# A change to a kernel

A Trainium2 kernel in Tile. Each change is traced through the code before it is run; then its result is given, and at the end why.

## The inputs

From the reference program:

~~~python
D_MODEL = 1024
BATCH = 1
SEQ = 256
DEPTH = 1
POOL_WINDOWS = (2, 4, 8, 16)
N_POOL_GROUPS = len(POOL_WINDOWS)
POOL_GROUP_DIM = D_MODEL // 8
POOL_WIDTH = N_POOL_GROUPS * POOL_GROUP_DIM
SSD_WIDTH = D_MODEL
SSD_HEAD_DIM = 64
SSD_HEADS = SSD_WIDTH // SSD_HEAD_DIM
SSD_GROUPS = 2
HEADS_PER_GROUP = SSD_HEADS // SSD_GROUPS
SSD_STATE = 128
SSD_CONV = 4
SSD_CHUNK = 128
CONV_DIM = SSD_WIDTH + 2 * SSD_GROUPS * SSD_STATE
MIX_WIDTH = POOL_WIDTH + SSD_WIDTH
IN_PROJ_DIM = POOL_WIDTH + SSD_WIDTH + CONV_DIM + SSD_HEADS
PEER_HEADS = 8
PEER_TOPK = 16
N_KEYS = 128
N_EXPERTS = N_KEYS * N_KEYS
D_KEY = 256
PEER_BLOCK = 128
N_MOD = 6
EPS = 1e-6
CHUNK = 64
LRU_WIDTH = D_MODEL
LRU_HEADS = 8
LRU_HEAD_DIM = LRU_WIDTH // LRU_HEADS
LRU_CONV = 4
LRU_C = 8.0
CONV_WIDTH = D_MODEL
CONV_GROUPS = 8
CONV_K = 3
N_BRANCHES = 2
IN_COLS = 2 * LRU_WIDTH + 3 * CONV_WIDTH + N_BRANCHES * D_MODEL
PEER_NKEYS = 128
PEER_N = PEER_NKEYS * PEER_NKEYS
PEER_DKEY = 256
def setup_inputs(seed=0):
    out = dict(first_inputs(seed))
    for name, value in second_inputs(seed + 1).items():
        if name != "x":
            out[name + "_2"] = value
    return out
def setup_inputs(seed=0):
    import zlib
    import numpy as np
    out = dict(_drawn_inputs(seed))
    spreads = {}
    factors = {'norm_mix': 2.856,
     'norm_ffn': 3.074,
     'pool_b': 3.633,
     'conv_b': 3.037,
     'ssd_norm': 3.465,
     'conv_a_b_2': 2.71,
     'b_a_2': 41.267,
     'b_x_2': 28.609,
     'final_g_2': 23.828,
     'd_skip': 19.202}
    for name, (base, spread) in spreads.items():
        noise = np.random.default_rng([zlib.crc32(name.encode()), seed]).standard_normal(out[name].shape)
        drawn = base * np.exp(spread * noise) if base else spread * noise
        out[name] = __import__('jax').numpy.asarray(drawn.astype(out[name].dtype))
    for name, factor in factors.items():
        out[name] = (out[name] * factor).astype(out[name].dtype)
    return out
~~~

## The kernel

This version passes the check below. Parts that the changes do not touch are left out, as marked.

~~~python
import numpy as _np
import concourse.bass as bass
import concourse.bacc as _bacc
import concourse.tile as _tile
from concourse import mybir as _mybir
from concourse.bass_utils import run_bass_kernel_spmd as _run
F32 = _mybir.dt.float32
F32R = _mybir.dt.float32r
F16 = _mybir.dt.float16
I32 = _mybir.dt.int32
U32 = _mybir.dt.uint32
AF = _mybir.ActivationFunctionType
ALU = _mybir.AluOpType
AX = _mybir.AxisListType
PSUM = bass.MemoryType.PSUM
T = 256
D = 1024
KT = 8
NK = 128
# ... lines 20 to 26 stand in the diff
SHARE = 4
LEAD = 12
TRAIL = 8
DRIP = 2.0
UP = 32768.0
RAW = 3
PREP = 2
NEG = -3.0e38
_VECS = [("c", 8), ("b_ada", 48), ("norm_mix", 8), ("norm_ffn", 8), ("pool_b", 4), ("pool_scale", 4),
         ("conv_w", 48), ("conv_b", 12), ("ssd_norm", 8), ("d_skip", 8), ("norm_final", 8),
         ("norm1", 8), ("conv_a_w", 32), ("conv_a_b", 8), ("b_a", 8), ("b_x", 8), ("lam", 8),
         ("conv_b_w", 24), ("norm2", 8), ("final", 8)]
_VOFF = {}
_n = 0
for _k, _w in _VECS:
    _VOFF[_k] = (_n, _w)
    _n += _w
NV = _n
class Net:
    def __init__(self, tc, a, out):
        self.tc, self.nc, self.a, self.out = tc, tc.nc, a, out
        self.items = []
        self.fetched = self.prepped = self.taken = 0
    def v(self, name, j=0, n=1):
        o, w = _VOFF[name]
        return self.vecs[:, o + j:o + j + n]
    def sbuf(self, name, bufs=1, side="left"):
        return self.tc.tile_pool(name=name, bufs=bufs, side=side, reuse_waits="tile")
    def psum(self, name, bufs):
        return self.tc.tile_pool(name=name, bufs=bufs, space=PSUM, reuse_waits="tile")
    def plan(self, key, index, eng=None, spare=False):
        self.items.append([key, index, eng, None, spare])
    def fetch_to(self, n):
        while self.fetched < min(n, len(self.items)):
            it = self.items[self.fetched]
            it[3] = self.stream.tile([128, KT, 128], F32, name="raw", bufs=RAW)
            self.nc.sync.dma_start(it[3], self.a[it[0]][it[1]])
            self.fetched += 1
    def high(self, n):
        it = self.items[n]
        if isinstance(it[3], tuple):
            return
        self.fetch_to(n + 1)
        if it[4]:
            hi, lo = self.extra
        else:
            hi = self.stream.tile([128, KT, 128], F32R, name="whi", bufs=3)
            lo = self.stream.tile([128, KT, 128], F32R, name="wlo", bufs=3)
        self.nc.scalar.copy(hi, it[3])
        it[3] = it[3], hi, lo
    def low(self, n):
        it = self.items[n]
        if len(it[3]) == 3:
            raw, hi, lo = it[3]
            (self.nc.gpsimd if it[2] == "pool" else self.nc.vector).tensor_sub(lo, raw, hi.bitcast(F32))
            it[3] = hi, lo
    def prep_to(self, n):
        while self.prepped < min(n, len(self.items)):
            self.high(self.prepped)
            self.low(self.prepped)
            self.prepped += 1
            self.fetch_to(self.prepped + RAW)
    def take(self, key, index, prep=PREP):
        n = self.taken
        it = self.items[n]
        assert it[:2] == [key, index], (it[:2], key, index)
        self.prep_to(n + prep + 1)
        self.taken += 1
        return it[3]
    def split(self, hi, lo, src):
        self.nc.scalar.copy(hi, src)
        self.nc.vector.tensor_sub(lo, src, hi.bitcast(F32))
    def product_steps(self, ps, key, index, xh, xl, clear=True, prep=PREP):
        nc = self.nc
        hi, lo = self.take(key, index, prep)
        for k in range(KT):
            nc.tensor.matmul(ps, hi[:, k], xh[:, k], start=k == 0 and clear, stop=False, skip_group_check=True)
            nc.tensor.matmul(ps, hi[:, k], xl[:, k], start=False, stop=False, skip_group_check=True)
            nc.tensor.matmul(ps, lo[:, k], xh[:, k], start=False, stop=k == KT - 1, skip_group_check=True)
            yield
    def product(self, ps, *args, **kw):
        for _ in self.product_steps(ps, *args, **kw):
            pass
        return ps
    def proj(self, key, index, xh, xl):
        return self.product(self.pp.tile([128, T], F32, name="mm"), key, index, xh, xl)
    def pair(self, ps, steps, xh, xl, prep=PREP):
        gens = [self.product_steps(ps[n], *steps[n], xh, xl, prep=prep - n) for n in range(2)]
        for k in range(KT):
            for g in gens:
                next(g)
            yield
        for g in gens:
            next(g, None)
    def rsqrt(self, y, v, t):
# ... lines 122 to 125 left out
        for _ in range(3):
# ... lines 127 to 149 left out
        ps = self.pm.tile([128, T], F32, name="sm")
        self.nc.tensor.matmul(ps, self.ones, dg.rearrange("p c t -> p (c t)"), start=True, stop=True)
        return ps
    def row(self, ps):
        self.nc.scalar.copy(self.rrow, ps)
        return self.rrow
    def square(self, x):
        sq = self.sqs.pop(0)
        self.sqs.append(sq)
# ... lines 159 to 161 left out
        self.acc_sq = (self.pm.tile([128, 2, w.shape[2]], F32, name="sm"), w)
        return self.acc_sq[0]
    def add_sum(self, sq, k):
        ps, w = self.acc_sq
# ... lines 166 to 174 left out
    def total_sum(self):
        ps = self.pm.tile([128, 2, 1], F32, name="sm")
# ... lines 177 to 179 left out
        self.sqs.append(self.total)
        return ps
    def norm_steps(self, x, r, g, shift, wk):
        nc = self.nc
        ts = {}
        for k in range(KT + 1):
            if k < KT:
                t = wk.tile([128, T], F32, name="nt", bufs=3)
                nc.vector.scalar_tensor_tensor(t, x[:, k], g[:, k:k + 1], r, op0=ALU.mult, op1=ALU.mult)
                if shift is None:
                    nc.scalar.copy(self.hh[:, k], t)
                else:
                    nc.scalar.activation(self.hh[:, k], t, AF.Identity, bias=shift[:, k:k + 1])
                ts[k] = t
            if k > 0:
                t, k = ts.pop(k - 1), k - 1
                if shift is not None:
                    nc.vector.scalar_tensor_tensor(self.hl[:, k], t, shift[:, k:k + 1], self.hh[:, k].bitcast(F32),
                                                   op0=ALU.add, op1=ALU.subtract)
                else:
                    nc.vector.tensor_sub(self.hl[:, k], t, self.hh[:, k].bitcast(F32))
            yield
    def lead_in(self, ps, steps, sums, n, at, then):
        both = self.pair(ps[:2], steps[:2], self.gh, self.gl)
        sums = sums()
        for _ in range(at):
# ... lines 206 to 209 left out
        for _ in both:
            pass
        for j in (2, 3):
            for k, _ in enumerate(self.product_steps(ps[j], *steps[j], self.gh, self.gl)):
# ... lines 214 to 225 left out
    def lead_split(self, k, g):
# ... lines 227 to 231 left out
        if k < KT:
            nc.scalar.mul(self.gh[:, k, :T], self.x[:, k], g[:, k:k + 1])
# ... lines 234 to 237 left out
    def silu_c(self, th):
        nc = self.nc
        nc.scalar.activation(th, self.crow, AF.Tanh, scale=0.5)
        nc.scalar.mul(self.crow, self.crow, 0.5)
# ... lines 242 to 245 left out
    def ada(self, j, pool=False):
        w = self.aw.pop(j)
# ... lines 248 to 255 left out
    def log1p_exp(self, out, e, shape, pool):
# ... lines 257 to 265 left out
        yield
        for d in (15, 13, 11, 9, 7, 5, 3):
            nc.vector.scalar_tensor_tensor(p, p, 1.0 / d, z2, op0=ALU.add, op1=ALU.mult)
            if d % 6 == 3:
                yield
        nc.vector.scalar_tensor_tensor(p, p, 1.0, z, op0=ALU.add, op1=ALU.mult)
        nc.vector.tensor_scalar(out, p, 2.0, None, op0=ALU.mult)
    def softplus(self, out, x, shape, pool):
        nc = self.nc
        m = pool.tile(shape, F32, name="sm", bufs=1)
# ... lines 276 to 278 left out
        yield
        yield from self.log1p_exp(m, e, shape, pool)
        nc.vector.scalar_tensor_tensor(out, x, 0.0, m, op0=ALU.max, op1=ALU.add)
    def conv(self, out, src, n, w, name, f, bias=None):
# ... lines 283 to 286 left out
        nc.scalar.activation(out, src, AF.Identity, scale=col(n - 1), bias=0.0 if bias is None else bias)
# ... lines 288 to 291 left out
    def plan_mixer1(self):
        for n, i in enumerate(self.M1):
# ... lines 294 to 298 left out
    def mixer1(self, constants):
        tc, nc, a = self.tc, self.nc, self.a
        with self.sbuf("m1") as m1, self.sbuf("w1", 2) as wk, self.psum("q1", 3) as self.pp, self.psum("p1", 3) as px:
# ... lines 302 to 307 left out
            with self.sbuf("early") as self.ap:
# ... lines 309 to 311 left out
                def load(n):
                    for _ in range(n):
                        if todo:
                            self.ada_load(todo.pop(0))
# ... lines 316 to 324 left out
                for b in range(2):
# ... lines 326 to 329 left out
                    nc.scalar.copy(self.crow[:, 512 * b:512 * b + 512], pc.rearrange("p a b -> p (a b)"))
# ... lines 331 to 336 left out
                def scaled(k):
# ... lines 338 to 342 left out
                    if k < 6:
                        nc.scalar.activation(self.hh[:, k], xs[:, k], AF.Identity, scale=g[:, k:k + 1],
                                             bias=m[:, k:k + 1])
                        nc.scalar.activation(h[k], xs[:, k], AF.Identity, scale=g[:, k:k + 1], bias=m[:, k:k + 1])
                    else:
                        nc.vector.tensor_scalar(h[k], xs[:, k], g[:, k:k + 1], m[:, k:k + 1], op0=ALU.mult,
                                                op1=ALU.add)
                        nc.scalar.copy(self.hh[:, k], h[k])
                def rest(k):
                    nc.vector.tensor_sub(self.hl[:, k], h.pop(k), self.hh[:, k].bitcast(F32))
# ... lines 353 to 356 left out
                first = [self.pp.tile([128, T], F32, name="mm") for _ in range(2)]
                both = self.pair(first, [("w_in", i) for i in self.M1[:2]], self.hh, self.hl, prep=1)
                for f in range(KT):
                    self.add_sum(self.square(self.x[:, f]), f)
                for k in range(KT):
# ... lines 362 to 379 left out
                    for f in rests.get(k, ()):
                        rest(f)
                    if k == 6:
                        for _ in range(5):
                            next(both)
                self.prep_to(3)
                for _ in both:
# ... lines 387 to 419 left out
            def time_steps(pd):
                dtr = m1.tile([16, T], F32, name="dtr")
                nc.scalar.copy(dtr, pd[:16])
                yield
                pt = px.tile([128, 2, 16], F32, name="aux")
                for c in range(2):
                    nc.tensor.transpose(pt[:, c], dtr[:, c * 128:c * 128 + 128], self.ident[:16, :16])
                dtx = m1.tile([128, 2, 16], F32, name="dtx")
                nc.vector.tensor_add(dtx, pt, v16[:, None, :16].to_broadcast([128, 2, 16]))
                yield from self.softplus(dtT, dtx, [128, 2, 16], m1)
                da = m1.tile([128, 2, 16], F32, name="da")
                nc.vector.tensor_mul(da, dtT, aneg[:, None, :].to_broadcast([128, 2, 16]))
                yield
                yield
# ... lines 434 to 439 left out
                nc.scalar.copy(asT, pb[:, :2])
                nc.scalar.copy(ah, pa.rearrange("p c t -> p (c t)"))
                yield
# ... lines 443 to 445 left out
                yield
            def b_rows():
# ... lines 448 to 450 left out
                nc.scalar.copy(Bt, pb)
            def scores():
                pc = px.tile([128, 2, 2, 128], F32, name="aux")
                for gi in range(2):
                    for c in range(2):
                        s = slice(c * 128, c * 128 + 128)
                        nc.tensor.matmul(pc[:, gi, c], bc[:, gi, s], bc[:, 2 + gi, s], start=True, stop=True)
                post.append(lambda: nc.vector.tensor_mul(
                    cbt.rearrange("p g c t -> p (g c) t"), pc.rearrange("p g c t -> p (g c) t"),
                    U[:, None, :].to_broadcast([128, 4, 128])))
            def steps_in(q):
                for c in range(2):
                    pt = px.tile([128, 4, 128], F32, name="aux")
                    for j in range(4):
                        nc.tensor.transpose(pt[:, j], xs[:, 4 * q + j, c * 128:c * 128 + 128], self.ident)
                    def scaled(c=c, pt=pt):
                        nc.vector.tensor_mul(xdt[:, c, 8 * q:8 * q + 8],
                                             pt.rearrange("p a (b e) -> p (a b) e", e=64),
                                             dtT[:, c, 8 * q:8 * q + 8, None].to_broadcast([128, 8, 64]))
                    post.append(scaled)
            xes = []
            def states_in(gi):
# ... lines 473 to 475 left out
                xes.append(xe)
            def states(gi):
                ph = px.tile([128, 512], F32, name="aux")
                nc.tensor.matmul(ph, Bt[:, gi], xes.pop().rearrange("p a b -> p (a b)"), start=True, stop=True)
                nc.scalar.copy(hT[:, gi], ph)
            mts, ces = {}, {}
            def decays(p):
# ... lines 483 to 489 left out
                for j in range(2):
                    for c in range(2):
                        nc.scalar.activation(mt[:, j, c], pr[:, j, c * 128:c * 128 + 128], AF.Relu, scale=-1.0,
                                             bias=asT[:, c, 2 * p + j:2 * p + j + 1])
# ... lines 494 to 500 left out
                post.append(scaled)
            def outputs(p):
                gi = p // 4
                py = px.tile([128, T], F32, name="aux")
                mt, ce = mts.pop(p), ces.pop(p)
                for b in range(2):
                    h = 2 * p + b
                    q = slice(64 * b, 64 * b + 64)
# ... lines 509 to 514 left out
                def gated():
                    y = wk.tile([128, T], F32, name="yo", bufs=4)
                    nc.vector.scalar_tensor_tensor(y, xs[:, p], self.v("d_skip", p), py, op0=ALU.mult, op1=ALU.add)
                    nc.vector.scalar_tensor_tensor(y, y, 0.5, zs.pop(p), op0=ALU.mult, op1=ALU.mult)
                    def parts():
                        self.add_square(y, p)
                        gn = self.v("ssd_norm", p)
                        nc.scalar.mul(yh[:, 4 + p], y, gn)
                        post.append(lambda: nc.vector.scalar_tensor_tensor(
                            yl[:, 4 + p], y, gn, yh[:, 4 + p].bitcast(F32), op0=ALU.mult, op1=ALU.subtract))
                    post.append(parts)
                post.append(gated)
            wins = (2, 4, 8, 16)
            pooled = []
            def pool_in(i, ps):
# ... lines 530 to 532 left out
                nc.scalar.copy(u[:, 16:], ps)
# ... lines 534 to 542 left out
                pooled.append((i, mx))
            def pool_out():
                gi, mx = pooled.pop(0)
# ... lines 546 to 550 left out
                def parts():
                    nc.scalar.copy(yh[:, gi], t)
                    post.append(lambda: nc.vector.tensor_sub(yl[:, gi], t, yh[:, gi].bitcast(F32)))
                post.append(parts)
            def evac(i, ps):
                if i >= 12:
                    acc = wk.tile([128, T], F32, name="cva", bufs=3)
                    self.conv(acc, ps, 4, hcw, "conv_w", i - 12, bias=hcw[:, 48 + i - 12:49 + i - 12])
                    dst = xs[:, i - 12] if i < 20 else bc[:, i - 20]
                    def silu():
                        th = wk.tile([128, T], F32, name="th")
                        nc.scalar.activation(th, acc, AF.Tanh)
                        post.append(lambda: nc.vector.scalar_tensor_tensor(dst, th, 1.0, acc, op0=ALU.add,
                                                                           op1=ALU.mult))
                    post.append(silu)
                elif i < 4:
                    pool_in(i, ps)
                else:
# ... lines 569 to 571 left out
                    post.append(lambda: nc.vector.scalar_tensor_tensor(zs[i - 4], th, 1.0, ps, op0=ALU.add,
                                                                       op1=ALU.mult))
            late = list(range(16, 28)) + list(range(32, 36)) + [j for k in range(28, 32) for j in (k, 8 + k)]
            lates = list(late)
            def load(n):
                for _ in range(n):
                    if late:
                        self.ada_load(late.pop(0))
# ... lines 580 to 588 left out
            times = time_steps(first[0])
            next(times)
            evac(self.M1[1], first[1])
            for n, i in list(enumerate(self.M1))[2:]:
                ps = self.proj("w_in", i, self.hh, self.hl)
                if n == 3:
                    load(2)
                if n < 13:
# ... lines 597 to 600 left out
                    self.high(self.prepped)
                    next(times, None)
                else:
                    catch_up()
                    self.high(self.prepped)
# ... lines 606 to 615 left out
                if n >= 5:
                    self.ada(lates.pop(0), n in (22, 24))
# ... lines 618 to 620 left out
            def out(f):
                q = ps[f] = self.pp.tile([128, 2, T], F32, name="mm")
                self.product(q[:, 0], "w_outs", f, yh[:, 4:], yl[:, 4:])
# ... lines 624 to 632 left out
            def residual(f):
# ... lines 634 to 639 left out
                def parts():
                    self.add_square(self.x[:, f], f)
                    nc.scalar.mul(self.gh[:, f, :T], self.x[:, f], self.g1[:, f:f + 1])
                    post.append(lambda: nc.vector.scalar_tensor_tensor(
                        self.gl[:, f, :T], self.x[:, f], self.g1[:, f:f + 1], self.gh[:, f, :T].bitcast(F32),
                        op0=ALU.mult, op1=ALU.subtract))
                post.append(parts)
            nf1 = m1.tile([128, KT], F32, name="nf1")
            def modulation(k, n):
                ks = slice(k, k + n)
# ... lines 650 to 653 left out
                nc.scalar.copy(self.gh[:, ks, T:], sh)
                nc.vector.tensor_sub(self.gl[:, ks, T:], sh, self.gh[:, ks, T:].bitcast(F32))
            def ada():
                self.ada(lates.pop(0))
# ... lines 658 to 661 left out
            for _ in range(KT - 2):
# ... lines 663 to 667 left out
            for _ in two:
# ... lines 669 to 694 left out
    def plan_mixer2(self):
        for n, i in enumerate(self.M2):
# ... lines 697 to 699 left out
    def mixer2(self, sums, g):
        tc, nc, a = self.tc, self.nc, self.a
        with self.sbuf("m2") as m2, self.sbuf("w2", 2) as wk, self.psum("q2", 4) as self.pp, \
# ... lines 703 to 712 left out
            def p(i):
                return self.proj("w_in2", i, self.hh, self.hl)
            lead = [px.tile([128, T], F32, name="aux") for _ in range(2)]
            lead += [self.pp.tile([128, T], F32, name="mm") for _ in range(2)]
            r, row = self.lead_in(lead, [("w_in2", 8 + f) for f in range(4)], sums, 1, 4, (2, 4))
            norm = self.norm_steps(self.x, row, g, None, wk)
            for _ in range(3):
                next(norm)
            two = [self.pp.tile([128, T], F32, name="mm") for _ in range(2)]
            for k, _ in enumerate(self.pair(two, [("w_in2", 12), ("w_in2", 13)], self.hh, self.hl, prep=1)):
# ... lines 723 to 739 left out
            def gates(f):
# ... lines 741 to 744 left out
                nc.scalar.activation(tr, pr[:, 0], AF.Tanh, scale=0.5, bias=hb[:, f:f + 1])
                nc.scalar.activation(ti, pr[:, 1], AF.Tanh, scale=0.5, bias=hb[:, 8 + f:9 + f])
                nc.scalar.activation(al[:, f], tr, AF.Exp, scale=nsp[:, f:f + 1], bias=nsp[:, f:f + 1])
                nc.scalar.activation(th[:, f], tr, AF.Tanh, scale=sp[:, f:f + 1], bias=sp[:, f:f + 1])
# ... lines 749 to 751 left out
            for f in range(8):
                self.conv(xc[:, f], p(f), 4, self.v("conv_a_w", 0, 32), "conv_a_w", f, bias=self.v("conv_a_b", f))
# ... lines 754 to 760 left out
            for f in range(8):
                vb, cv = w(), w()
                nc.scalar.copy(vb, p(16 + f))
                if f == 0:
                    gates(7)
                    self.high(self.prepped)
# ... lines 767 to 782 left out
            for f in range(8):
# ... lines 784 to 786 left out
                if f < 7:
                    self.high(self.prepped)
# ... lines 789 to 792 left out
    def top16(self, srcs, vals, idxs, pool, n):
# ... lines 794 to 801 left out
        def first():
            eight(srcs, slice(0, 8))
            for c in two:
                reps.append(pool.tile([128, n], F32, name=f"rep{n}", bufs=2))
                nc.vector.match_replace(out=reps[c], in_to_replace=vals[c][:, 0:8], in_values=srcs[c], imm_value=NEG)
        yield first
        yield lambda: eight(reps, slice(8, 16))
    def decode(self, rt, I, P, K, h):
# ... lines 810 to 813 left out
            nc.vector.tensor_copy(kf.rearrange("p a n -> p n a"), I[:, 2 * h:2 * h + 2].rearrange("p s c a -> p (s c) a"))
            pi = rt.tile([128, 2, 2, 16], I32, name="pi", bufs=2)
            nc.vector.tensor_scalar(pi[:, 0], P[:, :, h].bitcast(I32), 4, None, op0=ALU.arith_shift_right)
            nc.vector.tensor_scalar(pi[:, 1], P[:, :, h].bitcast(I32), 15, None, op0=ALU.bitwise_and)
            pf = rt.tile([128, 16, 4], F16, name="pf", bufs=2)
            nc.vector.tensor_copy(pf.rearrange("p j n -> p n j"), pi.rearrange("p s c j -> p (s c) j"))
            nc.vector.tensor_tensor(oh, pf[:, :, None, :].to_broadcast([128, 16, 16, 4]),
                                    self.iota4[:, None].to_broadcast([128, 16, 16, 4]), op=ALU.is_equal)
        yield positions
        yield lambda: nc.vector.tensor_mul(oh, oh, kf[:, None, :, :].to_broadcast([128, 16, 16, 4]))
        yield lambda: nc.vector.tensor_reduce(K.rearrange("p s c h j -> p (s c) h j")[:, :, h],
                                              oh.rearrange("p j a n -> p n j a"), op=ALU.add, axis=AX.X)
    def softmax(self, rt, G, B):
        nc = self.nc
        def powers():
            nc.vector.tensor_tensor(G, B, B[:, :, 0:1].to_broadcast([128, 16, 16]), op=ALU.subtract)
            nc.scalar.activation(G, G, AF.Exp)
        def shares():
            s = rt.tile([128, 16, 1], F32, name="gs")
            nc.vector.tensor_reduce(s, G, op=ALU.add, axis=AX.X)
            nc.vector.reciprocal(s, s)
            nc.vector.tensor_mul(G, G, s.to_broadcast([128, 16, 16]))
        return powers, shares
    def peer_steps(self):
        out = [("lead", 0), ("lead", 1), ("lead", 2), ("lead", 3), ("q", 4), ("S", 0)]
        done = 1
        for j in range(5, 16):
            for _ in range(2):
                out.append(("S", done))
                done += 1
            out.append(("q", j))
        while done < N0:
            out.append(("S", done))
            done += 1
        out.append(("keys", 0))
        while done < N1:
            out.append(("E", done))
            done += 1
        for r in range(RING + HELD):
            out.append(("R" if r < RING else "H", done, r))
            done += 1
        out.append(("gate", 0))
        for n in range(NK):
            if done < NK:
                out.append(("S", done))
                done += 1
            out.append(("U", n))
        return out
    def plan_peer(self, wq, down, up):
        early, late = 2, False
        for st in self.peer_steps():
            if st[0] in ("q", "lead"):
                self.plan(wq, st[1], eng=None,
                          spare=st == ("lead", 1))
            elif st[0] in "SERH":
                self.plan(down, st[1], eng=None)
                if late:
                    early = max(early - 1, 0)
            elif st[0] == "gate":
                late = True
            elif st[0] == "U":
                self.plan(up, st[1], eng=None)
                early = max(early - 1, 0)
    def peer(self, wq, keys, down, up, gelu, g, shift, before, finish):
        tc, nc, a = self.tc, self.nc, self.a
        steps = self.peer_steps()
# ... lines 880 to 886 stand in the diff
            def S(i):
                return self.proj(down, i, self.hh, self.hl)
            with self.sbuf("rt") as rt:
                kt = rt.tile([128, 16, 128], F32, name="keys")
                V = rt.tile([128, 16, 2, 16], F32, name="V")
                I = rt.tile([128, 16, 2, 16], U32, name="I")
                B = rt.tile([128, 2, 8, 16], F32, name="B")
                P = rt.tile([128, 2, 8, 16], U32, name="P")
                K = rt.tile([128, 2, 2, 8, 16], F32, name="K")
                q = {}
                def query(j, ps):
                    q[j] = rt.tile([128, T], F32, name="qT", bufs=6)
                    nc.scalar.copy(q[j], ps)
                def score(j):
                    ps = self.pm.tile([128, 2, 128], F32, name="sm")
                    for c in range(2):
                        nc.tensor.matmul(ps[:, c], q[j][:, c * 128:c * 128 + 128], kt[:, j], start=True, stop=True)
                    sc = rt.tile([128, 2, 128], F32, name="sc", bufs=3)
                    nc.scalar.copy(sc, ps)
                    two = range(2)
                    work.extend((.9, fn) for fn in self.top16(
                        [sc[:, c] for c in two], [V[:, j, c] for c in two], [I[:, j, c] for c in two], rt, 128))
                    if j % 2:
                        h = j // 2
                        cand = [rt.tile([128, 16, 16], F32, name="cand", bufs=2) for _ in two]
                        def pairs():
                            for c in two:
                                nc.vector.tensor_add(cand[c], V[:, j - 1, c, :, None].to_broadcast([128, 16, 16]),
                                                     V[:, j, c, None, :].to_broadcast([128, 16, 16]))
                        work.append((.7, pairs))
                        work.extend((1.7, fn) for fn in self.top16(
                            [cand[c].rearrange("p a b -> p (a b)") for c in two], [B[:, c, h] for c in two],
                            [P[:, c, h] for c in two], rt, 256))
                        work.extend((1.3, fn) for fn in self.decode(rt, I, P, K, h))
                        if j == 15:
                            powers, shares = self.softmax(rt, G.rearrange("p c h a -> p (c h) a"),
                                                          B.rearrange("p c h a -> p (c h) a"))
                            work.insert(len(work) - 2, (.4, powers))
                            work.insert(len(work) - 1, (.5, shares))
                W = self.gh.shape[2]
                lead = [acc[j].rearrange("p b t -> p (b t)")[:, :W] for j in range(4)]
                def sums():
                    for _ in range(5):
                        yield
                    self.summed = self.total_sum()
                _, row = self.lead_in(lead, [(wq, j) for j in range(4)], sums, 0, 6, (3, 1))
                nc.sync.dma_start(kt, a[keys])
                norm = self.norm_steps(self.x, row, g, shift, rt)
                next(norm)
                next(norm)
                two = [self.pp.tile([128, T], F32, name="mm") for _ in range(2)]
                for _ in self.pair(two, [(wq, 4), (down, 0)], self.hh, self.hl):
                    next(norm, None)
                query(4, two[0])
                self.prep_to(self.taken + 2)
                for j in range(4):
                    q[j] = rt.tile([128, T], F32, name="qT", bufs=6)
                    nc.vector.tensor_mul(q[j], lead[j][:, :T], row)
                self.close_lead()
                x1 = self.sbuf("x1", side="right")
                X1 = x1.__enter__().tile([128, N1, T], F32, name="X1")
                nc.scalar.activation(X1[:, 0], two[1], gelu)
                if shift is not None:
                    qs = rt.tile([128, 4], F32, name="qs")
                    for j in range(4):
                        nc.scalar.copy(qs[:, j:j + 1], lead[j][:, T:T + 1])
                        nc.scalar.activation(q[j], q[j], AF.Identity, bias=qs[:, j:j + 1])
                xk = xd.tile([128, KT, T], F32, name="xk")
                nc.gpsimd.dma_start(xk, self.x)
                work = []
                scored = 0
                n = 6
                G = rt.tile([128, 2, 8, 16], F32, name="G")
# ... lines 960 to 973 stand in the diff
                while steps[n][0] != "keys" or work:
                    kind, j = steps[n][:2]
                    ready = len(q)
                    if kind == "q":
                        query(j, self.proj(wq, j, self.hh, self.hl))
                        n += 1
                    elif kind == "S":
                        nc.scalar.activation(X1[:, j], S(j), gelu)
                        n += 1
                    left = DRIP if kind == "S" else DRIP - 1.2
                    while left > 0:
                        if sum(c for c, _ in work) < DRIP and scored < min(ready, 16):
                            score(scored)
                            scored += 1
                        if not work:
                            break
                        c, fn = work.pop(0)
                        fn()
                        left -= c
                    if not work and scored == 16:
                        keysin = keysin or keys_in()
                        next(keysin, None)
                for _ in keysin:
                    pass
            n += 1
            with self.sbuf("dn") as dn:
                X2 = dn.tile([128, NK - N1, T], F32, name="X2")
                acts = {}
                def gated(i):
                    wf = X2[:, i - N1]
                    nc.vector.tensor_mul(wf, wf, acts.pop(i))
                held = {}
                with self.sbuf("og") as og:
                    hot = {}
                    ng = T // 4
                    seconds = {}
                    def one_hot2():
                        for m in range(SHARE - 1, ng, SHARE):
                            o2 = og.tile([128, 4, 128], F16, name="oh2", bufs=2)
# ... lines 1013 to 1019 stand in the diff
                            for _ in range(SHARE - 2):
                                yield
                    some = one_hot2()
                    def one_hots(m):
                        next(some, None)
                        if m >= ng:
                            return
                        ts = slice(2 * m, 2 * m + 2)
                        oh = og.tile([128, 2, 2, 128, 2], F16, name="oh", bufs=3)
                        k = 1 if m in seconds else 2
                        nc.vector.tensor_tensor(oh[:, :, :k], self.iota2[:, None, None].to_broadcast([128, 2, k, 128, 2]),
                                                kI[:, ts, :k, None].to_broadcast([128, 2, k, 128, 2]),
                                                op=ALU.is_equal)
                        yield
                        og1 = og.tile([128, 2, 2, 128, 2], F16, name="og1", bufs=2)
                        nc.vector.tensor_mul(og1, oh[:, :, :1].to_broadcast([128, 2, 2, 128, 2]),
                                             kG[:, ts, :, None].to_broadcast([128, 2, 2, 128, 2]))
# ... lines 1037 to 1061 stand in the diff
                            else:
                                held[i] = ps
                    side = ahead()
                    total = (N1 - N0 + RING + HELD) * KT
# ... lines 1066 to 1071 stand in the diff
                            next(side, None)
                            pulled += 1
                    for m in range(2):
                        for _ in one_hots(m):
                            pass
                        beside(0)
                    for m in range(ng + LAG):
                        if m < ng:
                            ahead_hots = one_hots(m + 2)
                            next(ahead_hots, None)
                            pool, tag = (self.pm, "sm") if m % 2 else (self.pp, "mm")
                            pg = pool.tile([128, 4, 128], F32, name=tag)
                            o2, o1 = hot.pop(m)
                            for j in range(4):
                                for b in range(2):
                                    nc.tensor.matmul(pg[:, j], o2[j], o1[:, j // 2, b, :, j % 2], start=b == 0, stop=b == 1,
                                                     skip_group_check=True)
                            pend.append(pg)
                        beside(m)
                        if m < LAG:
                            next(ahead_hots, None)
                        else:
                            pv = pend.pop(0).rearrange("p t e -> p e t")
                            ts = slice(t0, t0 + 4)
# ... lines 1096 to 1109 stand in the diff
                with self.sbuf("ga") as ga:
                    def act(i, ps):
                        g = ga.tile([128, T], F32, name="ge", bufs=2)
                        nc.scalar.activation(g, ps, gelu)
                        acts[i] = g
                        gated(i)
                    def weights(i):
                        if i >= NK:
                            return None
                        wf = X1[:, i] if i < N1 else X2[:, i - N1]
                        wh = ga.tile([128, T], F32R, name="wh", bufs=2)
                        wl = ga.tile([128, T], F32R, name="wl", bufs=2)
                        self.split(wh, wl, wf)
                        return wh, wl
                    def bank(d):
                        return acc[d % 4][:, d // 4]
                    def spread_up(i, d, hi, lo, wh, wl):
                        o = bank(d)
                        nc.tensor.matmul(o, hi[:, d], wh, start=i == 0 and d < 4, stop=False, skip_group_check=True)
                        nc.tensor.matmul(o, hi[:, d], wl, start=False, stop=False, skip_group_check=True)
                        nc.tensor.matmul(o, lo[:, d], wh, start=False, stop=i == NK - 1, skip_group_check=True)
                    waiting = list(acts)
                    for i in held:
                        act(i, held[i])
                    w = weights(0)
                    for kind, i in steps[n:]:
                        if waiting:
                            gated(waiting.pop(0))
                            if not waiting:
                                nc.gpsimd.dma_start(self.x, xk)
                        if kind == "S":
                            act(i, S(i))
                            continue
                        if i == N1 + 1:
                            x1.__exit__(None, None, None)
                            more = before()
                        if i > N1 + 1:
                            next(more, None)
                        wc, w = w, weights(i + 1)
                        if i < NK - 2:
                            hi, lo = self.take(up, i)
                            for d in range(8):
                                spread_up(i, d, hi, lo, *wc)
                        elif i == NK - 2:
                            before_last = (*self.take(up, i), *wc)
                            self.prep_to(self.taken + 3)
                        else:
                            hi, lo = self.take(up, i, prep=0)
                            for d in range(10):
                                if d < 8:
                                    spread_up(i - 1, d, *before_last)
                                if d > 1:
                                    spread_up(i, d - 2, hi, lo, *wc)
                                    finish(d - 2, bank(d - 2))
    def build(self):
        tc, nc, a = self.tc, self.nc, self.a
        self.plan_mixer1()
        self.plan_peer("w_query", "down", "up")
        self.plan_mixer2()
        self.plan_peer("w_query2", "down2", "up2")
        with tc.manual_schedule(), tc.tile_pool(name="const", bufs=1) as const, \
                tc.tile_pool(name="stream", bufs=2) as self.stream, \
                tc.tile_pool(name="np", bufs=1) as self.np, \
                tc.tile_pool(name="pm", bufs=2, space=PSUM) as self.pm:
            self.x = const.tile([128, KT, T], F32, name="x")
            self.vecs = const.tile([128, NV], F32, name="vecs")
# ... lines 1176 to 1184 left out
            self.hh = const.tile([128, KT, T], F32R, name="hh")
            self.hl = const.tile([128, KT, T], F32R, name="hl")
# ... lines 1187 to 1198 left out
            def before1():
                self.ap, self.abufs = self.open_lead(n=10), 1
                lam, e = self.v("lam", 0, 8), self.v("c", 0, 8)
                for _ in self.log1p_exp(e, e, [128, 8], self.ap):
                    yield
# ... lines 1204 to 1210 left out
                yield
                yield
                self.silu_c(self.ap.tile([128, D], F32, name="aw", bufs=1))
                for j in range(40, 48):
                    self.ada_load(j)
                    yield
                    yield
                    self.ada(j)
                self.ada_done(40, 48)
            def before2():
                self.lead_pool = self.sbuf("lead", side="right")
                self.scratch_in(self.lead_pool.__enter__(), 9)
                yield
            def first(d, ps):
# ... lines 1225 to 1227 left out
                sq.append(self.square(self.x[:, d]))
# ... lines 1229 to 1231 left out
            def second(d, ps):
# ... lines 1233 to 1238 left out
                else:
                    last.append(self.square(x))
                if d < 2:
                    nc.scalar.mul(x, x, self.v("final", d))
            def both_sums():
                self.summed = self.sums(og2)
                for d in range(KT):
                    if d and d % 2 == 0:
                        yield
                    self.add_sum(sq[d], d)
                while True:
                    yield
            self.mixer1(constants)
            self.peer("w_query", "keys", "down", "up", AF.Gelu, self.g1, self.mod[:, 24:32],
                      before1, first)
# ... lines 1254 to 1256 left out
            ps = self.pm.tile([128, 2], F32, name="sm")
            parts = [*last[:2], self.total, last[2]]
            for n, sq in enumerate(parts):
# ... lines 1260 to 1281 left out
def _layout(i):
# ... lines 1283 to 1287 left out
    def tiles(w, kc=None):
# ... lines 1289 to 1298 left out
    z["vecs"] = _np.ascontiguousarray(_np.concatenate([cols(src[k]) for k, _ in _VECS], axis=1))
# ... lines 1300 to 1314 left out
    for s, d, u in (("", "expert_down", "expert_up"), ("2", "peer_u_2", "peer_v_2")):
        w = i[d][0].reshape(NK, NK, KT, 128)
        z["down" + s] = _np.ascontiguousarray(w.transpose(0, 3, 2, 1))
# ... lines 1318 to 1337 left out
~~~

## The check

Each version is built for the chip and then run in the instruction-level simulator with its race detector on. The run must end, and the outputs must be finite and agree with the reference within bounds. A version can fail by a data race, a semaphore race, a deadlock, NaN or inf, wrong values, a read of memory that it has not written, or a refusal by the build. The simulator fills memory that was never written with NaN and refuses most reads of bytes that still belong to an earlier tile. Tile gives a tile its slot at its first write; tiles of one tag take their slots in the order in which the code first writes them, while other ready work may be reordered; a deadlock over slots is found when the kernel is built. The race detector takes semaphore waits and drains, with what follows from them, as order. Queue order serves between TensorE's matmuls and transposes, except in the row-tile case below; on another engine it does not order a compute instruction's write after an earlier compute instruction's read, whatever the distance. It also counts as data races, when nothing orders them, two engines on one PSUM bank and 32-partition quadrant, reads included; two matmuls from different row tiles of one tiling mode into one bank and quadrant; and two Pool instructions in which different Q7 cores both read or both write the same 16 partitions, the cores being counted from each operand's start partition. A wait on an engine's compute instruction covers its earlier compute instructions. Most reads of SBUF or PSUM bytes last written under another tensor's name are refused, padding included.

## Change 1, to the kernel above

~~~diff
--- before.py
+++ after.py
@@ -20,7 +20,7 @@
 H = 8
 EPS = 1e-6
 N0 = 34
-N1 = 48
+N1 = 64
 RING = 8
 HELD = 8
 LAG = 2
@@ -880,7 +880,7 @@
         with self.sbuf("pk") as pk, self.psum("ps", 2) as self.pp, self.psum("pacc", 1) as pacc, \
                 tc.tile_pool(name="xd", bufs=1, space=bass.MemoryType.DRAM) as xd:
             kI = pk.tile([128, T // 2, 2, 2], F16, name="kI")
-            kI2 = pk.tile([128, T], F32, name="kI2")
+            kI2 = pk.tile([128, T // 4 // SHARE, 4], F32, name="kI2")
             kG = pk.tile([128, T // 2, 2, 2], F16, name="kG")
             acc = [pacc.tile([128, 2, 256], F32, name=f"acc{i}") for i in (2, 3, 0, 1)]
             acc = acc[2:] + acc[:2]
@@ -960,14 +960,16 @@
                 def keys_in():
                     yield
                     for c in range(2):
-                        cs, qs = slice(c * 128, c * 128 + 128), slice(c * 64, c * 64 + 64)
+                        qs = slice(c * 64, c * 64 + 64)
                         pt = self.pm.tile([128, 3, 128], F32, name="sm")
                         pairs = pt.rearrange("p i (q t) -> p i q t", t=2)
                         for i, src in enumerate((K[:, 0, c], K[:, 1, c], G[:, c])):
                             nc.tensor.transpose(pt[:, i], src.rearrange("p a b -> p (a b)"), self.ident)
                         nc.scalar.copy(kI[:, qs].rearrange("p q k t -> p k q t"), pairs[:, :2])
                         nc.scalar.mul(kG[:, qs, 0], pairs[:, 2], UP)
-                        nc.scalar.copy(kI2[:, cs], pt[:, 1])
+                        some = 32 // SHARE
+                        nc.scalar.copy(kI2[:, c * some:c * some + some],
+                                       pt[:, 1].rearrange("p (g s t) -> p g s t", s=SHARE, t=4)[:, :, SHARE - 1])
                         nc.vector.scalar_tensor_tensor(kG[:, qs, 1], pairs[:, 2], UP, kG[:, qs, 0], op0=ALU.mult,
                                                        op1=ALU.subtract)
                 keysin = None
@@ -1013,7 +1015,7 @@
                             seconds[m] = [o2[:, j] for j in range(4)]
                             for j in range(4):
                                 nc.scalar.activation(o2[:, j], self.iota, AF.Abs, scale=-1.0,
-                                                     bias=kI2[:, 4 * m + j:4 * m + j + 1])
+                                                     bias=kI2[:, m // SHARE, j:j + 1])
                                 if j % 2:
                                     yield
                             nc.scalar.activation(o2, o2, AF.Relu, scale=-1.0, bias=1.0)
@@ -1037,25 +1039,30 @@
                         hot[m] = seconds.pop(m, None) or [oh[:, j // 2, 1, :, j % 2] for j in range(4)], og1
                     there = N0
                     t0 = 0
+                    def product(ps, i, **kw):
+                        for k, _ in enumerate(self.product_steps(ps, down, i, self.hh, self.hl, prep=1, **kw)):
+                            if k == 2:
+                                self.high(self.prepped)
+                            yield
                     def ahead():
                         nonlocal there
                         for kind, i, *r in steps[n:n + N1 - N0 + RING + HELD]:
                             if kind == "E":
                                 ps = acc[(i - N0) % 4][:, 0]
-                                yield from self.product_steps(ps, down, i, self.hh, self.hl)
-                                t1 = t0 + 8 if t0 else 0
+                                yield from product(ps, i)
+                                t1 = t0 + 4 if t0 else 0
                                 nc.scalar.activation(X1[:, i, t1:], ps[:, t1:], gelu)
                                 if not t0:
                                     there += 1
                                     continue
-                                t = og.tile([128, 128], F32, name="act", bufs=1)[:, :t1]
+                                t = og.tile([128, 192], F32, name="act", bufs=2)[:, :t1]
                                 nc.scalar.activation(t, ps[:, :t1], gelu)
                                 first.append((t1, X1[:, i, :t1], t))
                                 continue
                             r = r[0]
                             slot = (r + N1 - N0) % 4 if kind == "R" else r - RING
                             ps = acc[slot % 4][:, slot // 4]
-                            yield from self.product_steps(ps, down, i, self.hh, self.hl, clear=slot < 4)
+                            yield from product(ps, i, clear=slot < 4)
                             if kind == "R":
                                 acts[i] = self.x[:, r]
                                 nc.scalar.activation(acts[i], ps, gelu)
@@ -1066,6 +1073,17 @@
                     pulled = 0
                     pend = []
                     first = []
+                    late = []
+                    copies = []
+                    def rest():
+                        for pv, ts, k in copies:
+                            if k < N1:
+                                nc.scalar.mul(X1[:, k:, ts], pv[:, k:N1], 1.0 / UP)
+                            nc.scalar.mul(X2[:, :, ts], pv[:, N1:], 1.0 / UP)
+                        copies.clear()
+                        for o, t in late:
+                            nc.vector.tensor_mul(o, o, t)
+                        late.clear()
                     def beside(m):
                         nonlocal pulled
                         while pulled < min(total, LEAD + (total - LEAD - TRAIL) * m / ng):
@@ -1096,14 +1114,13 @@
                             nc.vector.scalar_tensor_tensor(X1[:, :there, ts], pv[:, :there], 1.0 / UP,
                                                            X1[:, :there, ts], op0=ALU.mult, op1=ALU.mult)
                             next(ahead_hots, None)
-                            if there < N1:
-                                nc.scalar.mul(X1[:, there:, ts], pv[:, there:N1], 1.0 / UP)
-                            nc.scalar.mul(X2[:, :, ts], pv[:, N1:], 1.0 / UP)
+                            rest()
+                            copies.append((pv, ts, there))
                             t0 += 4
                             while first and first[0][0] == t0:
-                                _, o, t = first.pop(0)
-                                nc.vector.tensor_mul(o, o, t)
                                 there += 1
+                                late.append(first.pop(0)[1:])
+                    rest()
                     for _ in side:
                         pass
                 n += N1 - N0 + RING + HELD + 1
~~~

### Trace

1. The diff, hunk by hunk.
   - `N1` 48 to 64: X1 becomes [128, 64, 256], X2 [128, 64, 256]; the step list and plan follow.
   - `kI2` becomes [128, 16, 4] F32.
   - `keys_in` copies only every fourth group of four tokens into `kI2`.
   - `one_hot2` reads `kI2[:, m // SHARE, j:j + 1]`.
   - A local `product` wraps `product_steps` with `prep=1` and calls `high` at k == 2. `t1 = t0 + 4`; tag "act" is 192 wide with 2 slots.
   - New lists `late` and `copies`, and `rest()`.
   - The consuming loop defers the ScalarE copies out of PSUM by one trip, with a last `rest()` at the end.

2. Step list with N1 = 64. The pairs for j = 5..15 give 22 S, so done = 23, then S up to 33. E covers 34..63 (30), R 64..71, H 72..79, then S 80..127 beside U 0..47. The plan and the run both use `peer_steps`, so `take`'s assert sees the same order. `n += N1 - N0 + RING + HELD + 1` skips 30 + 16 + gate, which matches.

3. `kI2` indexing. `pt[:, 1]` is 128 tokens, split g=8, s=4, t=4, and `[:, :, 3]` gives [128, 8, 4], matching `kI2[:, 8c:8c+8]`. Token c·128 + 16g + 12 + t belongs to group m = 32c + 4g + 3, and m // 4 = 8c + g. Readers use m = 3, 7, ..., 63, so indices 0..15, all written. `some` inside `keys_in` is local to it and does not touch the later `some = one_hot2()`. The bias is a [128, 1] fp32 SBUF operand, and the copy is a ScalarE read of PSUM into SBUF; both are legal.

4. Weight slots under `prep=1`. Taking item n leaves prepped = n+2. At k == 2, `high(n+2)` writes the third `whi`, in the slot of n−1, whose matmuls were all emitted earlier. The next take meets the tuple, so `high` returns and `low(n+2)` writes `lo`. Raw tiles: `fetch_to(prepped + RAW)` follows `low`, so three are live at most. Entering from S with prep 2, the last take n' left prepped = n'+3, which is n+2 for the first E: the same state. Leaving, `take` with prep 2 runs `low(n+2)`, then `high(n+3)` into the slot of the last H item, whose products end in `for _ in side`. No wait points to later work. The `spare` item is not near.

5. PSUM accumulators. R slots are (r+30) % 4 = (r+2) % 4, all below 4, so `clear` is true. H slots 0..7: slot 0 starts bank acc0 and clears the whole bank's bits, then sets columns 0..255; slot 4 has no start and overwrites columns 256..511, where the bits are clear. The Trainium skill's PSUM page gives this per-bank clearing. E uses `[:, 0]` with start true. No open group is cleared.

6. Pull counts. total = 46·8 = 368. `beside(m)` pulls up to 12 + 5.4375·m, so at most 6 per trip. E number e finishes at pull 8(e+1)+1. The last, e = 29, is pull 241, needing 240 < 12 + 5.4375m, so m = 42, where t0 = 160 and t1 = 164. Does 192 columns hold it? Yes, and `X1[:, i, t1:]` is never empty. With t0 = 0 (m ≤ 2), `t1 = 0` and `there += 1` come before the first STT.

7. Is each token of a row E multiplied exactly once? Take an E finishing in `beside(m)` with t0 = s, t1 = s+4.
   - Gelu goes to columns s+4 and on; `t` holds 0..s+3.
   - Trip m: the STT at s..s+3 uses the old `there`, leaving out the row. `rest()` copies group s−4 with its stored k, which is at most i. `copies` gains group s with the old `there`. t0 becomes s+4, so `there` rises and `late` gains the pair.
   - Trip m+1: the STT at s+4 includes the row. `rest()` copies group s into the row, then multiplies `X1[:, i, :s+4]` by `t`.
   
   Every group below s+4 has been copied by then, since `rest()` puts copies before `late`. The values are complete. Previously t1 was t0+8; the shorter lead is covered because the multiply itself moved one trip on.

8. The "act" slots. Finishes are 8 pulls apart and a trip pulls at most 6, so one per trip. A tile from trip m is read in `rest()` of m+1, and one from m+1 can be written before that: two live, two slots. A write in m+2 takes the slot whose read was emitted in m+1. That closes a slot deadlock.

9. Deferred PSUM read. `pg(m)` alternates between two tags of two slots, so `pg(m+4)` reuses the slot. `pg(m)` is read by the STT at m+2 and by `rest()` at m+3; the overwriting matmuls come in m+4, emitted later, and Tile orders them after the release. Do ScalarE and VectorE meet in one bank? In trip m they read `pv` of different groups, hence different banks; the STT and the later copy of one bank are serialised by Tile's bank tracking. The last group is flushed by the `rest()` after the loop, before S reuses "mm". `late` is empty of E work well before then.

10. X2 and the gate phase. `pv[:, N1:]` is [128, 64, 4], X2 the same. acts 64..79 index X2 0..15. X1 is last read by weights(63) at i = 62; the exit is at i = 65. `before` then gets 62 calls (66..127); the printed part of `before1` has about 22 yields, so only a very long unseen stretch at 1204 to 1210 could matter. `open_lead` runs only at the first `next`, after the exit, into 64 KiB freed rather than 48.

11. Space. While rt is live, X1 adds 16 KiB: rt is near 38 KiB, stream 36 KiB, pk 2.25 KiB, X1 64 KiB and the constants about 28 KiB, near 168 KiB of about 208. In the og phase X1 + X2 stays at 131072 bytes; "act" goes from 512 to 1536, `kI2` from 1024 to 256, a net +256 bytes. Known parts: 131072 + 36864 stream + 2304 pk + 13824 og = 184064, plus x, hh, hl 24576 and vecs 1104, which is 209744 against about 212992. The rest of the constants and `np` are left out, so the total cannot be formed; 3248 bytes remain for them, while the earlier form left 3504 and fitted.

12. Weighing. Values, slots, banks and order all close. The riskiest access is the deferred read of `pv`, closed by the four-slot rotation of `pg` with `rest()` at m+3. The one open point is whether 256 more bytes fit in the og phase; if not, the build would refuse. The forecast is that it passes.

Verdict before the run: it passes the check (chance of passing: 84 in 100).

### Result

The version passed the check. It also gave the right result on a Trainium2 chip.

## Why change 1 passed

A near version deadlocked:

~~~text
DeadlockException: Deadlock detected!
Tile act_4621 (needed by I-4622, InstActivation from kernel.py::1057) is waiting for a slot of tag 'act' (without tag= or offset=, a tile's tag is its name) of pool 'og' (bufs=1); all of that tag's slots are held by act_4572.
Tile sm_4639 (needed by I-4640, InstMatmult from kernel.py::1103) is waiting for a slot of tag 'sm' (without tag= or offset=, a tile's tag is its name) of pool 'pm' (bufs=2); all of that tag's slots are held by sm_4492, sm_4559.
[cut]
~~~

From that version to this one (the hunks that bear on the fault; 5 others are left out):

~~~diff
--- before.py
+++ after.py
@@ -1049,10 +1051,10 @@
                                 ps = acc[(i - N0) % 4][:, 0]
                                 yield from product(ps, i)
-                                t1 = t0 + 8 if t0 else 0
+                                t1 = t0 + 4 if t0 else 0
                                 nc.scalar.activation(X1[:, i, t1:], ps[:, t1:], gelu)
                                 if not t0:
                                     there += 1
                                     continue
-                                t = og.tile([128, T], F32, name="act", bufs=1)[:, :t1]
+                                t = og.tile([128, 192], F32, name="act", bufs=2)[:, :t1]
                                 nc.scalar.activation(t, ps[:, :t1], gelu)
                                 first.append((t1, X1[:, i, :t1], t))
~~~

With `t1` unchanged, delaying the multiplies into `rest()` lengthens the life of the "act" tile by a trip, and that is where this version could most easily have broken. A row E that finishes in `beside(m)` writes `t`. Its read, `nc.vector.tensor_mul(o, o, t)`, now sits in a `rest()`, which is emitted after `beside` in its trip.

The near version kept `t1 = t0 + 8` and `bufs=1`. The row then matched `first[0][0] == t0` at the end of trip m+1, and its multiply came in `rest()` of trip m+2. With total 368 a trip pulls 5.4375 steps on average and at most 6, while rows finish 8 pulls apart. The next "act" write therefore falls in trip m+1 or m+2, ahead of the read that would free the single slot. The message says so: `act_4621` waits while the slot is held by `act_4572`. The full "sm" tag is likely downstream, because the PSUM reads in later `rest()` calls come after the blocked activation.

With `t1 = t0 + 4` the match comes in trip m and the multiply in `rest()` of trip m+1. At most one row finishes per trip, so two tiles are live at once, and `og.tile([128, 192], F32, name="act", bufs=2)` holds both. The last row has t1 = 164, within 192. The deciding rule is that a tile's slot passes on only after its last use, while `tc.manual_schedule()` has each engine issue its instructions in the order written, so the blocked activation holds up the ScalarE copies written after it.

The trace in hindsight. Step 8 decided it: it counted one finish per trip, two live tiles and two slots, which is exactly what the near version lacked. Step 7's value argument holds, but its remark that the multiply "itself moved one trip on" is true only when counted from the match in `first`, not from the row's finish. For a row finishing in trip m, the old code multiplied in trip m+1 (t0 reached s+8 there), and the new code also multiplies in trip m+1. The other counts hold when recomputed: 368 pulls, m = 42, t1 = 164, 13824 bytes of og and 209744 bytes of known parts. Step 11 left open whether 256 more bytes fit beside the left-out constants, and step 10 rested on unseen yields; the pass settles both.

To carry over. When a read of a rotating tile is deferred by a trip, or its producers are made to finish more often, count how many later writes of that tag are emitted before the read, and compare the tiles then live with `bufs`.
